# A change to a kernel

A Trainium2 kernel in Tile. Each change is traced through the code before it is run; then its result is given, and at the end why.

## The inputs

From the reference program:

~~~python
D_MODEL = 2048
BATCH = 1
SEQ = 512
DEPTH = 2
CHUNK = 64
Q_BLOCK = 128
N_A = DEPTH // 2
N_B = DEPTH - N_A
RWKV_HEAD = 64
RWKV_HEADS = D_MODEL // RWKV_HEAD
DECAY_LORA = max(32, int(round(1.8 * D_MODEL ** 0.5 / 32)) * 32)
AAA_LORA = max(32, int(round(1.8 * D_MODEL ** 0.5 / 32)) * 32)
GN_EPS = 64e-5
DIFF_HEADS = D_MODEL // 256
DIFF_HEAD_DIM = D_MODEL // DIFF_HEADS // 2
SUBLN_EPS = 1e-5
DEEPNORM_ALPHA = (2.0 * DEPTH) ** 0.25
DEEPNORM_BETA = (8.0 * DEPTH) ** -0.25
LN_EPS = 1e-5
kernel_name = "yoco_rwkv7_diffattn_deepnorm"
_drawn_inputs = setup_inputs
def setup_inputs(seed: int = 0) -> dict:
    key = jax.random.key(seed)
    ks = jax.random.split(key, 32)
    C, H, N, dh = D_MODEL, RWKV_HEADS, RWKV_HEAD, DIFF_HEAD_DIM
    f32 = jnp.float32
    nrm = lambda k, shape, s: jax.random.normal(k, shape, f32) * s
    return {
        "x": jax.random.normal(ks[0], (BATCH, SEQ, C), f32),
        "a_mu_proj": jax.random.uniform(ks[1], (N_A, 4, C), f32),
        "a_mu_lora": jax.random.uniform(ks[2], (N_A, 2, C), f32),
        "a_w_in": nrm(ks[3], (N_A, 4, C, C), C ** -0.5),
        "a_w0": jax.random.uniform(ks[4], (N_A, C), f32, -6.0, 0.0),
        "a_w1": nrm(ks[5], (N_A, C, DECAY_LORA), C ** -0.5),
        "a_w2": nrm(ks[6], (N_A, DECAY_LORA, C), 0.1 * DECAY_LORA ** -0.5),
        "a_a0": nrm(ks[7], (N_A, C), 0.5),
        "a_a1": nrm(ks[8], (N_A, C, AAA_LORA), C ** -0.5),
        "a_a2": nrm(ks[9], (N_A, AAA_LORA, C), 0.3 * AAA_LORA ** -0.5),
        "a_k_k": 0.85 + nrm(ks[10], (N_A, C), 0.05),
        "a_k_a": 1.0 + nrm(ks[11], (N_A, C), 0.05),
        "a_r_k": -0.04 + nrm(ks[12], (N_A, H, N), 0.1),
        "a_gn_g": 1.0 + nrm(ks[13], (N_A, C), 0.05),
        "a_gn_b": nrm(ks[14], (N_A, C), 0.01),
        "a_w_out": nrm(ks[15], (N_A, C, C), C ** -0.5 * DEEPNORM_BETA),
        "w_k_shared": nrm(ks[16], (C, C), C ** -0.5),
        "w_v_shared": nrm(ks[17], (C, C), C ** -0.5),
        "b_w_qg": nrm(ks[18], (N_B, C, 2 * C), C ** -0.5),
        "b_lambda": nrm(ks[19], (N_B, 4, dh), 0.1),
        "b_subln_g": 1.0 + nrm(ks[20], (N_B, 2 * dh), 0.05),
        "b_w_out": nrm(ks[21], (N_B, C, C), C ** -0.5 * DEEPNORM_BETA),
        "ln_g": 1.0 + nrm(ks[22], (DEPTH, C), 0.05),
        "ln_b": nrm(ks[23], (DEPTH, C), 0.01),
    }
def setup_inputs(seed=0):
    import zlib
    import numpy as np
    out = dict(_drawn_inputs(seed))
    spreads = {}
    factors = {'a_mu_lora': 5.817,
     'a_w1': 8.0,
     'a_w2': 8.0,
     'a_a1': 2.852,
     'a_a2': 2.835,
     'a_k_k': 7.453,
     'a_k_a': 6.206,
     'a_gn_g': 6.546,
     'a_gn_b': 25.435,
     'b_lambda': 8.0,
     'b_subln_g': 8.0,
     'ln_b': 3.693}
    for name, (base, spread) in spreads.items():
        noise = np.random.default_rng([zlib.crc32(name.encode()), seed]).standard_normal(out[name].shape)
        drawn = base * np.exp(spread * noise) if base else spread * noise
        out[name] = __import__('jax').numpy.asarray(drawn.astype(out[name].dtype))
    for name, factor in factors.items():
        out[name] = (out[name] * factor).astype(out[name].dtype)
    return out
~~~

## The kernel

This version passes the check below.

~~~python
import math
from contextlib import ExitStack
import numpy as np
import concourse.bass as bass
import concourse.tile as tile
from concourse import mybir
from concourse._compat import with_exitstack
F32 = mybir.dt.float32
F32R = mybir.dt.float32r
I32 = mybir.dt.int32
AF = mybir.ActivationFunctionType
ALU = mybir.AluOpType
AX = mybir.AxisListType
PSUM = bass.MemoryType.PSUM
DRAM = bass.MemoryType.DRAM
P = 128
C = 2048
T = 512
NT = C // P
HALF = 8
L = 64
NCH = T // L
NPAIR = NT
GRP = 4
LORA = 96
K0 = math.exp(-0.5)
ALPHA = (2.0 * 2) ** 0.25
LN_EPS = 1e-5
GN_EPS = 64e-5
SUBLN_EPS = 1e-5
NH = 8
WL = 3
DH = 128
SCALE = DH ** -0.5
LAM_INIT = 0.8 - 0.6 * math.exp(-0.3 * 1)
RSQRT_SEED = float(0x5F1FFFF9)
RS_C = -0.703952253 * 0.375
C_ID, C_ONE, C_OB, C_CEN, C_LE, C_LT, C_HS, C_SC, C_DIST = 0, 128, 256, 384, 512, 576, 640, 642, 1154
N_DIST = 128 + 256 + 384 + 512
N_CONST = C_DIST + N_DIST
VECS = ["mu0", "mu1", "mu2", "mu3", "ml0", "ml1", "w0", "a0", "kk", "ka", "rk", "gg", "gb", "lg0", "lg1", "lb0", "lb1"]
def const_table():
    t = np.zeros((P, N_CONST), np.float32)
    i = np.arange(P)
    same = (i[:, None] // L == i[None, :] // L).astype(np.float32)
    t[:, C_ID:C_ID + P] = np.eye(P)
    t[:, C_ONE:C_ONE + P] = 1.0
    t[:, C_OB:C_OB + P] = same
    t[:, C_CEN:C_CEN + P] = np.eye(P) - same / L
    j = (i % L)[:, None]
    s = np.arange(L)[None, :]
    t[:, C_LE:C_LE + L] = j <= s
    t[:, C_LT:C_LT + L] = j < s
    t[:, C_HS] = i < L
    t[:, C_HS + 1] = i >= L
    t[:, C_SC:C_SC + T] = (np.arange(T) % L != 0)[None, :]
    o = C_DIST
    for b in range(4):
        n = (b + 1) * P
        tq = b * P + i[:, None]
        tk = np.arange(n)[None, :]
        d = np.abs(tq - tk).astype(np.float32)
        d[(tk // L) > (tq // L)] = 1e30
        t[:, o:o + n] = d
        o += n
    return t
class Fill:
    def __init__(self):
        self.t, self.jobs = 0, []
    def add(self, job, delay=0):
        self.jobs.append([self.t + delay, job])
    def tick(self):
        self.t += 1
        for j in list(self.jobs):
            if j[0] <= self.t:
                try:
                    j[0] = self.t + next(j[1])
                except StopIteration:
                    self.jobs.remove(j)
    def drain(self):
        while self.jobs:
            self.tick()
@with_exitstack
def trunk(ctx, tc, xT, wts, vecs, w1, a1, wa2, lamb, subg, consts, outT):
    nc = tc.nc
    V, S, G = nc.vector, nc.scalar, nc.gpsimd
    fill = Fill()
    def mm(*args, **kw):
        tc.keep_in_program_order(nc.tensor.matmul(*args, **kw))
    def transpose(*args):
        tc.keep_in_program_order(nc.tensor.transpose(*args))
    def dma(dst, src):
        tc.keep_in_program_order(nc.sync.dma_start(dst, src))
    def dma_x(dst, src):
        tc.keep_in_program_order(G.dma_start(dst, src))
    const = ctx.enter_context(tc.tile_pool(name="const", bufs=1))
    dram = ctx.enter_context(tc.tile_pool(name="dram", bufs=1, space=DRAM))
    wp = ctx.enter_context(tc.tile_pool(name="wp", bufs=2))
    xa = ctx.enter_context(tc.tile_pool(name="xa", bufs=NT))
    ps_mm = ctx.enter_context(tc.tile_pool(name="ps_mm", bufs=2, space=PSUM))
    cst = const.tile([P, C_SC], F32, name="cst")
    ident = cst[:, C_ID:C_ID + P]
    ones = cst[:, C_ONE:C_ONE + P]
    onesb = cst[:, C_OB:C_OB + P]
    cen = cst[:, C_CEN:C_CEN + P]
    m_le = cst[:, C_LE:C_LE + L]
    m_lt = cst[:, C_LT:C_LT + L]
    hsel = cst[:, C_HS:C_HS + 2]
    vec = const.tile([P, len(VECS), NT], F32, name="vec")
    dma(vec, vecs)
    def vcol(name, m):
        k = VECS.index(name)
        return vec[:, k, m:m + 1]
    omu = const.tile([P, 6, NT], F32, name="omu")
    V.tensor_scalar(omu, vec[:, 0:6], -1.0, 1.0, ALU.mult, ALU.add)
    der = const.tile([P, 4, NT], F32, name="der")
    V.tensor_scalar_mul(der[:, 0], vec[:, VECS.index("w0")], 0.5)
    V.tensor_scalar_mul(der[:, 1], vec[:, VECS.index("a0")], 0.5)
    V.tensor_scalar_mul(der[:, 2], vec[:, VECS.index("ka")], 0.5)
    V.tensor_scalar(der[:, 3], vec[:, VECS.index("ka")], -0.5, 1.0, ALU.mult, ALU.add)
    blocks = [(wts[f"in{i}"], m) for i in range(4) for m in range(NT)] + [(wts["oa"], m) for m in range(NT)]
    order = []
    for h in range(NH):
        order += [(h, kind, e) for kind in ("kvqg" if h < NH - 2 else "kvq") for e in range(2)]
    order += [(h, "g", e) for h in (NH - 2, NH - 1) for e in range(2)]
    blocks += [(wts[kind], 2 * h + e) for h, kind, e in order]
    blocks += [(wts["ob"], m) for m in range(NT)]
    paired = [i * NT for i in range(4)] + [5 * NT]
    QT = 4
    quarters = []
    for b in range(len(blocks)):
        if b in paired:
            quarters += [(b + e, q) for q in range(4) for e in range(2)]
        elif b - 1 not in paired:
            quarters += [(b, q) for q in range(4)]
    halves = [(b, q // 2) for b, q in quarters if q % 2 == 0]
    raws, wparts, place = {}, {}, {bq: i for i, bq in enumerate(quarters)}
    loaded = [0]
    def w_load():
        if loaded[0] < len(halves):
            b, hf = halves[loaded[0]]
            loaded[0] += 1
            w, m = blocks[b]
            raws[b, hf] = wp.tile([P, HALF, P], F32, tag="wraw", name="wraw", bufs=WL)
            dma(raws[b, hf], w[m, :, hf * HALF:(hf + 1) * HALF, :])
    def w_split(i):
        if i < len(quarters):
            b, q = quarters[i]
            k = q % 2 * QT
            raw = raws[b, q // 2][:, k:k + QT]
            hi = wp.tile([P, QT, P], F32R, tag="whi", name="whi", bufs=3)
            lo = wp.tile([P, QT, P], F32R, tag="wlo", name="wlo", bufs=3)
            S.copy(hi, raw)
            V.tensor_sub(lo, raw, hi.bitcast(F32))
            wparts[b, q] = (hi, lo)
            if q % 2:
                w_load()
    at = [0]
    def step(ps, b, kt, xparts):
        k = kt % QT
        if k == 0:
            w_split(place[b, kt // QT] + 2)
        hi, lo = wparts[b, kt // QT]
        xh, xl = xparts[kt]
        mm(ps, lhsT=hi[:, k, :], rhs=xh, start=(kt == 0), stop=False)
        mm(ps, lhsT=hi[:, k, :], rhs=xl, start=False, stop=False)
        mm(ps, lhsT=lo[:, k, :], rhs=xh, start=False, stop=(kt == NT - 1))
    def product(xparts, after=None):
        ps = ps_mm.tile([P, T], F32, tag="mm", name="mm")
        for kt in range(NT):
            step(ps, at[0], kt, xparts)
            if after is not None:
                after(kt)
            fill.tick()
        at[0] += 1
        return ps
    def products(xparts, n, begin, end, make=None, after=None):
        first = 0
        if at[0] in paired:
            pss = [ps_mm.tile([P, T], F32, tag="mm", name="mm") for _ in range(2)]
            for e in range(2):
                begin(e)
            for kt in range(NT + 1):
                if make is not None:
                    make()
                if kt < NT:
                    step(pss[0], at[0], kt, xparts)
                    fill.tick()
                if kt == NT - 1:
                    end(0, pss[0])
                if kt:
                    step(pss[1], at[0] + 1, kt - 1, xparts)
                    fill.tick()
            end(1, pss[1])
            at[0] += 2
            first = 2
        for p in range(first, n):
            begin(p)
            end(p, product(xparts, after if p == n - 1 else None))
    def split(src, pool):
        hi = pool.tile([P, T], F32R, tag="xh", name="xh")
        lo = pool.tile([P, T], F32R, tag="xl", name="xl")
        S.copy(hi, src)
        V.tensor_sub(lo, src, hi.bitcast(F32))
        return hi, lo
    def rsqrt(src, pool, shape, tag, bufs=2, act=False):
        def t(n):
            return pool.tile(shape, F32, tag=tag + n, name="nr" + n, bufs=bufs)
        def square(dst, y, scale):
            if act:
                S.activation(dst, y, AF.Square, scale=scale)
            else:
                V.scalar_tensor_tensor(dst, y, scale * scale, y, ALU.mult, ALU.mult)
        y, u = t("y"), t("u")
        V.tensor_scalar(y.bitcast(I32), src.bitcast(I32), -0.5, RSQRT_SEED, ALU.mult, ALU.add)
        square(u, y, 1.0)
        V.tensor_mul(u, u, src)
        V.scalar_tensor_tensor(y, u, -2.38924456, y, ALU.add, ALU.mult)
        square(u, y, 0.703952253)
        V.tensor_mul(u, u, src)
        V.scalar_tensor_tensor(u, u, -10.0 / 3.0, u, ALU.add, ALU.mult)
        V.scalar_tensor_tensor(y, u, 5.0, y, ALU.add, ALU.mult)
        return y
    def x_tile(m, first=False):
        xt = pm.tile([P, T + 1], F32, tag="xin", name="xin", bufs=3)
        (dma if first else dma_x)(xt, xT[m])
        return xt
    def mix(xt, i, m, on_pool):
        sc, mu = omu[:, i, m:m + 1], vec[:, i, m:m + 1]
        xp = xt[:, 0:T]
        t = pm.tile([P, T], F32, tag="xm", name="xm", bufs=3)
        S.mul(t, xt[:, 1:T + 1], sc)
        if on_pool:
            G.tensor_scalar(xp, xp, mu, 0.0, ALU.mult, ALU.add)
            G.tensor_add(t, t, xp)
        else:
            V.scalar_tensor_tensor(t, xp, mu, t, ALU.mult, ALU.add)
        return t
    class Mixed:
        def __init__(self, i):
            self.i, self.parts, self.x = i, [], []
        def make(self):
            m = len(self.parts)
            while len(self.x) < min(m + 4, NT):
                self.x.append(x_tile(len(self.x), self.i == 0 and len(self.x) < 3))
            lo = xa.tile([P, T], F32R, tag="xl", name="xl")
            hi = xa.tile([P, T], F32R, tag="xh", name="xh")
            raw = mix(self.x[m], self.i, m, m % 3 == 2)
            S.copy(hi, raw)
            V.tensor_sub(lo, raw, hi.bitcast(F32))
            self.parts.append((hi, lo))
        def early(self, kt):
            if kt % 2 == 0:
                self.make()
        def late(self):
            if len(self.parts) < NT:
                self.make()
    def dtile(name, shape):
        return dram.tile(shape, F32, name=name)
    def dtiles(name, shape):
        return [dtile(f"{name}{p}", shape) for p in range(NPAIR)]
    d_r, d_y = (dtiles(n, [P, T]) for n in ("d_r", "d_y"))
    d_ar = dtiles("d_ar", [P, 2, T])
    d_be = dtiles("d_be", [P, NCH, P])
    d_kz = dtiles("d_kz", [P, 2 * T + NCH])
    d_rb = dtiles("d_rb", [P, NCH, L])
    NSYS = GRP * 2 * NCH
    H2 = L // 2
    d_at = [dtile(f"d_at{g}", [NSYS, L, L]) for g in range(NPAIR // GRP)]
    d_x = [dtile(f"d_x{g}", [NSYS, L, L]) for g in range(NPAIR // GRP)]
    d_xt = [dtile(f"d_xt{g}", [NSYS, H2, H2]) for g in range(NPAIR // GRP)]
    lo_, hi_ = slice(0, L), slice(L, P)
    HEADS = ((0, lo_), (1, hi_))
    done = set()
    def until(*keys):
        while not all(k in done for k in keys):
            yield 1
    def ch(t):
        return t.rearrange("p (c t) -> p c t", t=L)
    def over(m, shape):
        return m.rearrange("p (o t) -> p o t", o=1).broadcast_to(shape)
    ctxM = ExitStack()
    pm = ctxM.enter_context(tc.tile_pool(name="pm", bufs=1))
    ctx1 = ExitStack()
    p1 = ctx1.enter_context(tc.tile_pool(name="p1", bufs=1))
    ps_b = [ctx1.enter_context(tc.tile_pool(name="ps_k", bufs=6, space=PSUM))]
    def big():
        return ps_b[0].tile([P, T], F32, tag="big", name="big")
    h_w = p1.tile([LORA, T], F32, name="h_w")
    h_a = p1.tile([LORA, T], F32, name="h_a")
    scm = p1.tile([P, T], F32, name="scm")
    ctx0 = ExitStack()
    p0 = ctx0.enter_context(tc.tile_pool(name="p0", bufs=1, side="right"))
    w2t = {}
    def load_w2(p):
        w2s = p1.tile([LORA, 2, P], F32, tag="w2s", name="w2s", bufs=2)
        dma(w2s, wa2[:, :, p * P:(p + 1) * P])
        w2t[p] = w2s
    def low_rank():
        w1s = p0.tile([P, NT, LORA], F32, name="w1s")
        a1s = p0.tile([P, NT, LORA], F32, name="a1s")
        dma(w1s, w1)
        dma(a1s, a1)
        dma(scm, consts[:, C_SC:C_SC + T])
        yield 4
        ps_w = big()
        ps_a = big()
        for m in range(NT):
            xt = x_tile(m)
            yield 4
            tw = mix(xt, 4, m, False)
            ta = mix(xt, 5, m, True)
            yield 5
            mm(ps_w[:LORA], lhsT=w1s[:, m, :], rhs=tw, start=(m == 0), stop=(m == NT - 1))
            yield 1
            mm(ps_a[:LORA], lhsT=a1s[:, m, :], rhs=ta, start=(m == 0), stop=(m == NT - 1))
        S.activation(h_w, ps_w[:LORA], AF.Tanh)
        S.copy(h_a, ps_a[:LORA])
        done.add("lora")
    def store_r(p, rs):
        yield 3
        dma(d_r[p], rs)
        done.add(("r", p))
    for j in range(WL):
        if j == 2:
            dma(cst, consts[:, :C_SC])
        w_load()
        if j == 0:
            xr = Mixed(0)
            xr.make()
    w_split(0)
    w_split(1)
    xr.make()
    xr.make()
    xk = Mixed(1)
    fill.add(low_rank(), 34)
    def begin_r(p):
        if p == NPAIR - 2:
            load_w2(0)
    def end_r(p, ps):
        rs = p0.tile([P, T], F32, tag="rs", name="rs", bufs=2)
        S.copy(rs, ps)
        fill.add(store_r(p, rs))
    products(xr.parts, NPAIR, begin_r, end_r, xr.late, xk.early)
    while "lora" not in done or ("r", NPAIR - 1) not in done:
        fill.tick()
    ctx0.close()
    ctxI = ExitStack()
    inv = ctxI.enter_context(tc.tile_pool(name="inv", bufs=1, side="right"))
    bda = inv.tile([P, 4, P], F32, name="bda")
    bdx2 = inv.tile([P, 4, P], F32, name="bdx2")
    G.memset(bda, 0.0)
    G.memset(bdx2, 0.0)
    bd1 = [p1.tile([P, NCH, P], F32, name=f"bd1{i}") for i in range(2)]
    for t_ in bd1:
        G.memset(t_, 0.0)
    def t1(name, bufs=1):
        return p1.tile([P, T], F32, tag=name, name=name, bufs=bufs)
    pre = {}
    def decay(p):
        rt = t1("rt", 2)
        dma(rt, d_r[p])
        w2s = w2t.pop(p)
        yield 2
        if p + 1 < NPAIR:
            load_w2(p + 1)
        pw = big()
        mm(pw, lhsT=w2s[:, 0], rhs=h_w, start=True, stop=True)
        sg = t1("sg")
        S.activation(sg, pw, AF.Tanh, scale=0.5, bias=der[:, 0, p:p + 1])
        V.tensor_scalar(sg, sg, 0.5, 0.5, ALU.mult, ALU.add)
        cs = t1("cs")
        V.tensor_tensor_scan(cs, scm, sg, 0.0, ALU.mult, ALU.add)
        gx = p1.tile([P, NCH, L + 1], F32, tag="gx", name="gx", bufs=2)
        G.memset(gx[:, :, 0:1], 1.0)
        S.activation(gx[:, :, 1:L + 1], ch(cs), AF.Exp, scale=-K0)
        gi = t1("gi", 2)
        S.activation(gi, cs, AF.Exp, scale=K0)
        yield 3
        pa = big()
        mm(pa, lhsT=w2s[:, 1], rhs=h_a, start=True, stop=True)
        ta = t1("ta", 2)
        S.activation(ta, pa, AF.Tanh, scale=0.5, bias=der[:, 1, p:p + 1])
        kp = t1("kp", 2)
        S.activation(kp, ta, AF.Identity, scale=der[:, 2, p:p + 1], bias=der[:, 3, p:p + 1])
        AR = p1.tile([P, 2, T], F32, tag="AR1", name="AR1", bufs=2)
        V.tensor_mul(ch(AR[:, 1]), ch(rt), gx[:, :, 1:L + 1])
        kz = p1.tile([P, 2 * T + NCH], F32, tag="kz", name="kz", bufs=2)
        V.tensor_copy(kz[:, 2 * T:], gx[:, :, L:L + 1].rearrange("p c o -> p (c o)"))
        pre[p] = (rt, gx, gi, ta, kp, AR, kz)
    def phase1(p, ks):
        rt, gx, gi, ta, kp, AR, kz = pre.pop(p)
        sq = t1("sq")
        S.activation(sq, ks, AF.Square, scale=vcol("kk", p))
        V.tensor_mul(kp, ks, kp)
        yield 2
        pn = big()
        for b in range(4):
            mm(pn[:, 2 * b:2 * b + 2], lhsT=sq[:, b * P:(b + 1) * P], rhs=hsel, start=True, stop=True)
        nv = p1.tile([P, 8], F32, tag="nv", name="nv", bufs=2)
        V.tensor_scalar_max(nv, pn[:, 0:8], 1e-24)
        rn = rsqrt(nv, p1, [P, 8], "n8")
        rb = p1.tile([P, 8, L], F32, tag="rb", name="rb")
        S.mul(rb, rn.rearrange("p (b o) -> p b o", o=1).broadcast_to([P, 8, L]), RS_C)
        V.scalar_tensor_tensor(kz[:, T:2 * T], rt, vcol("rk", p), kp, ALU.mult, ALU.mult)
        yield 5
        bd = bd1[p % 2]
        pi = big()
        for b in range(4):
            mm(pi[:, b * P:(b + 1) * P], lhsT=rb[:, 2 * b:2 * b + 2, :].rearrange("p a b -> p (a b)"), rhs=ident,
               start=True, stop=True)
        kk = t1("kkn")
        V.scalar_tensor_tensor(kk, ks, vcol("kk", p), pi, ALU.mult, ALU.mult)
        V.tensor_mul(ch(AR[:, 0]), ch(kk), gx[:, :, 0:L])
        V.scalar_tensor_tensor(kk, ta, 1.0, kk, ALU.add, ALU.mult)
        for h, r in HEADS:
            V.scalar_tensor_tensor(bd[r, :, h * L:(h + 1) * L], ch(kk[r]), 0.5, ch(gi[r]), ALU.mult, ALU.mult)
        yield 5
        V.tensor_mul(kz[:, 0:T], kp, gi)
        dma(d_ar[p], AR)
        yield 1
        ab = p1.tile([P, 2, NCH, L], F32, tag="ab", name="ab", bufs=2)
        for q in range(2):
            cq = slice(q * 4, q * 4 + 4)
            pab = big()
            for i in range(4):
                c = q * 4 + i
                mm(pab[:, i * P:(i + 1) * P], lhsT=bd[:, c, :], rhs=AR[:, :, c * L:(c + 1) * L], start=True, stop=True)
            pv = pab.rearrange("p (c two t) -> p c two t", two=2, t=L)
            S.copy(ab[:, 0, cq], pv[:, :, 0])
            V.tensor_tensor(ab[:, 1, cq], pv[:, :, 1], over(m_le, [P, 4, L]), ALU.mult)
            yield 2
        dma(d_kz[p], kz)
        dma(d_be[p], bd)
        yield 3
        dma(d_rb[p], ab[:, 1])
        g, pl = p // GRP, p % GRP
        for h, r in HEADS:
            s0 = (pl * 2 + h) * NCH
            dma(d_at[g][s0:s0 + NCH].rearrange("c j t -> j c t"), ab[r, 0])
        done.add(("p1", p))
    NS = 4
    def solve(g):
        yield from until(("p1", g * GRP + GRP - 1))
        yield 6
        z = inv.tile([P, H2, H2], F32, tag="z", name="z")
        at_ = inv.tile([P, H2, H2], F32, tag="at", name="at")
        for b in range(2):
            q = slice(b * H2, (b + 1) * H2)
            dma(at_[b * NSYS:(b + 1) * NSYS], d_at[g][:, q, q])
        G.memset(z, 0.0)
        G.memset(z.rearrange("p i c -> p (i c)")[:, 0::H2 + 1], 1.0)
        yield 6
        E = G
        for j in range(H2 - 1):
            n = j + 1
            ni = H2 - 1 - j
            tm = inv.tile([P, 256], F32, tag="tm", name="tm")
            tv = tm[:, 0:ni * n].rearrange("p (i c) -> p i c", c=n)
            E.tensor_tensor(tv, z[:, j:j + 1, 0:n].broadcast_to([P, ni, n]),
                            at_[:, j, j + 1:H2].rearrange("p (i o) -> p i o", o=1).broadcast_to([P, ni, n]), ALU.mult)
            E.tensor_tensor(z[:, j + 1:H2, 0:n], z[:, j + 1:H2, 0:n], tv, ALU.subtract)
            yield 2
        zt = inv.tile([P, H2, H2], F32, tag="at", name="zt")
        V.tensor_copy(zt[NSYS:P], z[NSYS:P].rearrange("p i c -> p c i"))
        yield 8
        for b in range(2):
            q = slice(b * H2, (b + 1) * H2)
            dma(d_x[g][:, q, q], z[b * NSYS:(b + 1) * NSYS])
        dma(d_xt[g], zt[NSYS:P])
        done.add(("inv", g))
    def join(g):
        yield from until(("inv", g))
        yield 6
        def sets(ap):
            return ap.rearrange("(e s) j t -> s j e t", s=4)
        for pl in range(GRP):
            sy = slice(pl * 16, pl * 16 + 16)
            x1r = inv.tile([P, NS, H2], F32, tag="x1r", name="x1r")
            for s4 in range(4):
                r = slice(s4 * H2, (s4 + 1) * H2)
                dma(bda[r, :, r], sets(d_at[g][sy, 0:H2, H2:L])[s4])
                dma(bdx2[r, :, r], sets(d_xt[g][sy])[s4])
                dma(x1r[r], sets(d_x[g][sy, 0:H2, 0:H2])[s4])
            yield 10
            pw = big()
            for e in range(NS):
                mm(pw[:, e * H2:(e + 1) * H2], lhsT=bda[:, e, :], rhs=x1r[:, e, :], start=True, stop=True)
            wv = inv.tile([P, NS, H2], F32, tag="wv", name="wv")
            S.copy(wv, pw[:, 0:NS * H2].rearrange("p (e c) -> p e c", c=H2))
            yield 2
            px = big()
            for e in range(NS):
                mm(px[:, e * H2:(e + 1) * H2], lhsT=bdx2[:, e, :], rhs=wv[:, e, :], start=True, stop=True)
            xv = inv.tile([P, NS, H2], F32, tag="xv", name="xv")
            S.mul(xv, px[:, 0:NS * H2].rearrange("p (e c) -> p e c", c=H2), -1.0)
            yield 3
            for s4 in range(4):
                dma(sets(d_x[g][sy, H2:L, 0:H2])[s4], xv[s4 * H2:(s4 + 1) * H2])
            done.add(("x", g * GRP + pl))
        done.add(("solve", g))
    def each_group(f):
        for g in range(NPAIR // GRP):
            yield from f(g)
    fill.add(each_group(solve))
    fill.add(each_group(join))
    xv_ = Mixed(2)
    def begin_k(p):
        fill.add(decay(p), (8, 16, 9)[p] if p < 3 else 0)
    def end_k(p, ps):
        ks = t1("ks", 2)
        S.copy(ks, ps)
        fill.add(phase1(p, ks))
    products(xk.parts, NPAIR, begin_k, end_k, xk.late, xv_.early)
    ctx2 = ExitStack()
    p2 = None
    fixed, vts, lds, sts = {}, {}, {}, {}
    def open_p2():
        nonlocal p2, ps_u, ps_y
        ctx1.close()
        p2 = ctx2.enter_context(tc.tile_pool(name="p2", bufs=2, reuse_waits="tile"))
        ps_b[0] = ctx2.enter_context(tc.tile_pool(name="ps_b", bufs=3, space=PSUM))
        ps_u = ctx2.enter_context(tc.tile_pool(name="ps_u", bufs=2, space=PSUM))
        ps_y = ctx2.enter_context(tc.tile_pool(name="ps_y", bufs=1, space=PSUM))
        for nm in ("K", "X"):
            fixed[nm] = p2.tile([P, NCH, P], F32, name=f"bd{nm}", bufs=1)
            G.memset(fixed[nm], 0.0)
        for i in range(2):
            fixed[i] = p2.tile([P, 2, NCH, P], F32, name=f"qs{i}", bufs=1)
            G.memset(fixed[i], 0.0)
    ps_u = ps_y = None
    def load_b(p):
        yield from until(("p1", p))
        B = p2.tile([P, NCH, P], F32, tag="B", name="B", bufs=1)
        dma(B, d_be[p])
        lds[p] = [B]
    def load_k(p):
        for h, r in HEADS:
            dma(fixed["K"][r, :, (1 - h) * L:(2 - h) * L], ch(d_kz[p][r, 0:T]))
        yield 0
    def load_ar(p):
        AR = p2.tile([P, 2, T], F32, tag="AR", name="AR", bufs=1)
        dma(AR, d_ar[p])
        lds[p].append(AR)
        done.add(("ar", p))
        yield 0
    def load_x(p):
        yield from until(("x", p))
        X = fixed["X"]
        g, pl = p // GRP, p % GRP
        R = p2.tile([P, NCH, 2, L], F32, tag="R", name="R", bufs=1)
        bz = p2.tile([P, T], F32, tag="bz", name="bz", bufs=1)
        gls = p2.tile([P, NCH], F32, tag="gls", name="gls", bufs=3)
        dma(R[:, :, 1, :], d_rb[p])
        dma(bz, d_kz[p][:, T:2 * T])
        dma(gls, d_kz[p][:, 2 * T:])
        for h, r in HEADS:
            s0 = (pl * 2 + h) * NCH
            m_ = h * L + H2
            dma(X[h * L:m_, :, h * L:m_], d_x[g][s0:s0 + NCH, 0:H2, 0:H2].rearrange("c i e -> i c e"))
            dma(X[m_:(h + 1) * L, :, h * L:(h + 1) * L], d_x[g][s0:s0 + NCH, H2:L].rearrange("c i e -> i c e"))
        sts[p] = dict(R=R, bz=bz, gls=gls)
        done.add(("ldx", p))
    def start_loads(p, delay=0):
        for f in (load_b, load_ar, load_x, load_k):
            fill.add(f(p), delay)
    def phase2(p):
        yield from until(("v", p), ("ar", p), ("ldx", p))
        if p >= 2:
            yield from until(("chain", p - 2))
        (B, AR), vt, st = lds.pop(p), vts.pop(p), sts[p]
        R = st["R"]
        K, X, Q = fixed["K"], fixed["X"], fixed[p % 2]
        LAR = p2.tile([P, 2, 2, NCH, L], F32, tag="LAR", name="LAR")
        W = p2.tile([P, 2, NCH, 2, L], F32, tag="W", name="W")
        for h, r in HEADS:
            dma(LAR[r, h], d_ar[p][r].rearrange("p w (c t) -> p w c t", t=L))
        G.memset(W[lo_, 0, 0, 0], 0.0)
        G.memset(W[hi_, 1, 0, 0], 0.0)
        more = p + 1 < NPAIR
        for q in range(2):
            cq = slice(q * 4, q * 4 + 4)
            pt = big()
            for i in range(4):
                transpose(pt[:, i * P:(i + 1) * P], B[:, q * 4 + i, :], ident)
            ptv = pt.rearrange("p (c t) -> p c t", t=P)
            S.copy(R[lo_, cq, 0], ptv[lo_, :, 0:L])
            S.copy(R[hi_, cq, 0], ptv[hi_, :, L:P])
            yield 1
        if more:
            fill.add(load_b(p + 1), 3)
        for q in range(2):
            cq = slice(q * 4, q * 4 + 4)
            pk = big()
            for i in range(4):
                c = q * 4 + i
                mm(pk[:, i * P:(i + 1) * P], lhsT=K[:, c, :], rhs=AR[:, :, c * L:(c + 1) * L], start=True, stop=True)
            pkv = pk.rearrange("p (c two t) -> p c two t", two=2, t=L)
            for h, r in ((0, hi_), (1, lo_)):
                for w, msk in ((0, m_lt), (1, m_le)):
                    V.tensor_tensor(LAR[r, h, w, cq], pkv[r, :, w], over(msk[r], [L, 4, L]), ALU.mult)
            yield 2
        if more:
            fill.add(load_ar(p + 1), 3)
        pt = big()
        for c in range(NCH):
            cs = slice(c * L, (c + 1) * L)
            for h, r in ((0, hi_), (1, lo_)):
                mm(pt[r, cs], lhsT=vt[:, cs], rhs=cen[:, h * L:(h + 1) * L], start=True, stop=True)
            if c % 4 == 3:
                cq = slice(c - 3, c + 1)
                ptv = pt.rearrange("p (c o t) -> p c o t", t=L, o=1)[:, cq]
                S.copy(W[hi_, 0, cq], ptv[hi_].broadcast_to([L, 4, 2, L]))
                S.copy(W[lo_, 1, cq], ptv[lo_].broadcast_to([L, 4, 2, L]))
                yield 1
        for q in range(2):
            cq = slice(q * 4, q * 4 + 4)
            pt = big()
            for i in range(4):
                transpose(pt[:, i * P:(i + 1) * P], K[:, q * 4 + i, :], ident)
            ptv = pt.rearrange("p (c t) -> p c t", t=P)
            S.copy(Q[hi_, 0, cq, 0:L], ptv[hi_, :, 0:L])
            S.copy(Q[lo_, 1, cq, 0:L], ptv[lo_, :, L:P])
            yield 1
        if more:
            fill.add(load_k(p + 1), 3)
        for q in range(2):
            cq = slice(q * 4, q * 4 + 4)
            px = big()
            for i in range(4):
                c = q * 4 + i
                mm(px[:, i * P:(i + 1) * P], lhsT=X[:, c, :], rhs=R[:, c].rearrange("p a t -> p (a t)"), start=True, stop=True)
            pxv = px.rearrange("p (c t) -> p c t", t=P)
            S.mul(Q[lo_, 0, cq], pxv[lo_], -1.0)
            S.mul(Q[hi_, 1, cq], pxv[hi_], -1.0)
            yield 1 + (q == 0)
        pb_ = big()
        mm(pb_, lhsT=onesb, rhs=st["bz"], start=True, stop=True)
        bv = p2.tile([P, T], F32, tag="bv", name="bv")
        V.tensor_mul(bv, vt, pb_)
        if more:
            fill.add(load_x(p + 1), 3)
        st.update(W=W, Q=Q, bv=bv, LAR=LAR)
        yield 1
        done.add(("p2", p))
    def phases2():
        yield 8
        for p in range(NPAIR):
            yield from phase2(p)
    def chains():
        for p in range(NPAIR):
            yield from until(("p2", p))
            yield from chain(p)
            fill.add(post(p), 1)
    def chain(p):
        st = sts[p]
        W, LAR, Q, gls = st["W"], st["LAR"], st["Q"], st["gls"]
        py = ps_y.tile([P, T], F32, tag="y", name="y")
        for c in range(NCH):
            pu = ps_u.tile([P, T], F32, tag="u", name="u")
            for h, r in HEADS:
                mm(pu[r, 0:L], lhsT=LAR[:, h, 0, c], rhs=W[:, h, c, 0], start=True, stop=True)
            with tc.high_priority():
                S.copy(W[lo_, 0, c, 1], pu[lo_, 0:L])
                V.tensor_copy(W[hi_, 1, c, 1], pu[hi_, 0:L])
            cs = slice(c * L, (c + 1) * L)
            gl = gls[:, c:c + 1]
            if c + 1 < NCH:
                nl = p2.tile([P, L], F32, tag="nl", name="nl")
                for h, r in HEADS:
                    G.tensor_scalar(nl[r], W[r, h, c, 0], gl[r], 0.0, ALU.mult, ALU.add)
            yield 1
            if c + 1 < NCH:
                pm_ = ps_u.tile([P, T], F32, tag="u", name="u")
                for h, r in HEADS:
                    mm(pm_[r, 0:L], lhsT=Q[:, h, c, 0:L], rhs=W[:, h, c, 1], start=True, stop=True)
                with tc.high_priority():
                    for h, r in HEADS:
                        V.scalar_tensor_tensor(W[r, h, c + 1, 0], pm_[r, 0:L], gl[r], nl[r], ALU.mult, ALU.add)
            for h, r in HEADS:
                mm(py[r, cs], lhsT=W[:, h, c, 0], rhs=LAR[:, h, 1, c], start=True, stop=False)
                mm(py[r, cs], lhsT=W[:, h, c, 1], rhs=Q[:, h, c, L:P], start=False, stop=True)
            yield 1
        ys = p2.tile([P, T], F32, tag="ys", name="ys", bufs=1)
        S.copy(ys, py)
        st["ys"] = ys
        y2 = p2.tile([P, T], F32, tag="y2", name="y2", bufs=1)
        S.activation(y2, py, AF.Square)
        st["y2"] = y2
        done.add(("chain", p))
    def post(p):
        st = sts.pop(p)
        ys, y2, bv = st["ys"], st["y2"], st["bv"]
        yield 1
        pv = big()
        mm(pv, lhsT=onesb, rhs=y2, start=True, stop=True)
        V.tensor_scalar(y2, pv, 1.0 / L, GN_EPS, ALU.mult, ALU.add)
        rs = rsqrt(y2, p2, [P, T], "ng", 1, True)
        V.scalar_tensor_tensor(ys, ys, RS_C, rs, ALU.mult, ALU.mult)
        V.scalar_tensor_tensor(bv, ys, vcol("gg", p), bv, ALU.mult, ALU.add)
        yield 10
        dma(d_y[p], bv)
        done.add(("y", p))
    xg = Mixed(3)
    def begin_v(p):
        if p == 2:
            while ("p1", NPAIR - 1) not in done:
                fill.tick()
            open_p2()
            start_loads(0)
            fill.add(phases2())
            fill.add(chains())
    def end_v(p, ps):
        vts[p] = pm.tile([P, T], F32, tag="vt", name="vt", bufs=3)
        S.copy(vts[p], ps)
        done.add(("v", p))
    products(xv_.parts, NPAIR, begin_v, end_v, xv_.late, xg.early)
    while ("solve", NPAIR // GRP - 1) not in done:
        fill.tick()
    ctxI.close()
    ctxG = ExitStack()
    pg = ctxG.enter_context(tc.tile_pool(name="pg", bufs=2, side="right", reuse_waits="tile"))
    xb = None
    ths, oparts = {}, []
    def gates():
        for p in range(NPAIR):
            yield from until("xb", ("th", p))
            th = ths.pop(p)
            y = pg.tile([P, T], F32, tag="yl", name="yl")
            dma(y, d_y[p])
            yield 3
            V.scalar_tensor_tensor(y, y, vcol("gb", p), th, ALU.add, ALU.mult)
            hi = xb.tile([P, T], F32R, tag="xh", name="xh")
            lo = xb.tile([P, T], F32R, tag="xl", name="xl")
            S.mul(hi, y, 0.5)
            V.scalar_tensor_tensor(lo, y, 0.5, hi.bitcast(F32), ALU.mult, ALU.subtract)
            oparts.append((hi, lo))
            yield 1
    fill.add(gates())
    GL = 4
    def begin_g(p):
        nonlocal xb
        if p == GL:
            while ("y", NPAIR - 1) not in done:
                fill.tick()
            ctx2.close()
            ctxM.close()
            xb = ctx.enter_context(tc.tile_pool(name="xb", bufs=NT, reuse_waits="tile"))
            done.add("xb")
    def end_g(p, ps):
        th = pg.tile([P, T], F32, tag="th", name="th", bufs=GL + 1)
        S.activation(th, ps, AF.Tanh, scale=0.5)
        V.scalar_tensor_tensor(th, th, 1.0, ps, ALU.add, ALU.mult)
        ths[p] = th
        done.add(("th", p))
    products(xg.parts, NPAIR, begin_g, end_g, xg.late)
    fill.drain()
    ctxG.close()
    class Norm:
        def __init__(self, pool, psum):
            self.pool, self.psum, self.z, self.d_sb = pool, psum, [], None
        def t(self, tag, bufs=1):
            return self.pool.tile([P, T], F32, tag=tag, name=tag, bufs=bufs)
        def add(self, zt, m):
            if m == 0:
                pss = self.psum.tile([P, T], F32, tag="st", name="st")
                mm(pss, lhsT=ones, rhs=zt, start=True, stop=True)
                self.s = self.t("lns")
                S.mul(self.s, pss, 1.0 / P)
                V.tensor_sub(zt, zt, self.s)
                self.a1, self.a2 = zt, self.t("lna2")
                S.activation(self.a2, zt, AF.Square)
            elif m < NT - 1:
                q = self.t("lnq", 2)
                S.activation(q, zt, AF.Square)
                if m == 1:
                    a1 = self.t("lna1")
                    G.tensor_add(a1, self.a1, zt)
                    self.a1 = a1
                else:
                    G.tensor_add(self.a1, self.a1, zt)
                V.tensor_add(self.a2, self.a2, q)
            self.z.append(zt)
        def finish(self):
            last = self.z[-1]
            sq = self.t("lnq", 2)
            S.activation(sq, last, AF.Square)
            pt = self.psum.tile([P, T], F32, tag="st", name="st")
            for i, src in enumerate((self.a1, self.a2, last, sq)):
                for b in range(4):
                    mm(pt[:, i * 4 + b:i * 4 + b + 1], lhsT=src[:, b * P:(b + 1) * P], rhs=ones[:, 0:1],
                       start=True, stop=True)
            def c(n):
                return self.pool.tile([P, 4], F32, tag="lc" + n, name="lc" + n, bufs=1)
            mean, var, sq4 = c("m"), c("v"), c("s")
            V.tensor_scalar_mul(mean, pt[:, 0:4], 1.0 / C)
            V.tensor_scalar(var, pt[:, 4:8], 1.0 / C, LN_EPS, ALU.mult, ALU.add)
            V.scalar_tensor_tensor(mean, pt[:, 8:12], 1.0 / C, mean, ALU.mult, ALU.add)
            V.scalar_tensor_tensor(var, pt[:, 12:16], 1.0 / C, var, ALU.mult, ALU.add)
            V.tensor_mul(sq4, mean, mean)
            V.tensor_sub(var, var, sq4)
            q = rsqrt(var, self.pool, [P, 4], "nl", 1)
            V.scalar_tensor_tensor(mean, mean, RS_C, q, ALU.mult, ALU.mult)
            out = []
            for i, src in enumerate((q, mean)):
                wide = self.t(f"lw{i}")
                v3 = wide.rearrange("p (b t) -> p b t", t=P)
                b3 = src.rearrange("p (b o) -> p b o", o=1).broadcast_to([P, 4, P])
                if i == 0:
                    V.tensor_scalar_mul(v3, b3, RS_C)
                else:
                    S.copy(v3, b3)
                po = self.psum.tile([P, T], F32, tag=f"so{i}", name="so", bufs=1)
                for b in range(4):
                    mm(po[:, b * P:(b + 1) * P], lhsT=wide[:, b * P:(b + 1) * P], rhs=ident, start=True, stop=True)
                out.append(po)
            self.q, self.d = out
        def apply(self, out, z, bias, gain, ngain, on_pool):
            if on_pool:
                if self.d_sb is None:
                    self.d_sb = self.t("lnd")
                    S.copy(self.d_sb, self.d)
                V.tensor_mul(out, z, self.q)
                G.tensor_sub(out, out, self.d_sb)
                S.activation(out, out, AF.Identity, scale=gain, bias=bias)
            else:
                e = self.t("lne", 4)
                S.activation(e, self.d, AF.Identity, scale=ngain, bias=bias)
                V.tensor_mul(out, z, self.q)
                V.scalar_tensor_tensor(out, out, gain, e, ALU.mult, ALU.add)
    ctxL = ExitStack()
    pl_ = ctxL.enter_context(tc.tile_pool(name="pl", bufs=2, reuse_waits="tile"))
    ps_l = ctxL.enter_context(tc.tile_pool(name="ps_l", bufs=2, space=PSUM))
    ln = Norm(pl_, ps_l)
    lt = const.tile([P, 4], F32, name="lt")
    dma(lt, lamb)
    sgt = const.tile([P, 2], F32, name="sgt")
    dma(sgt, subg)
    nlam = const.tile([P, 1], F32, name="nlam")
    def lam():
        V.tensor_scalar_mul(sgt, sgt, 0.5 * (1.0 - LAM_INIT) * RS_C)
        lp = const.tile([P, 2], F32, name="lp")
        V.tensor_mul(lp[:, 0:1], lt[:, 0:1], lt[:, 1:2])
        V.tensor_mul(lp[:, 1:2], lt[:, 2:3], lt[:, 3:4])
        yield 8
        plm = ps_l.tile([P, T], F32, tag="st", name="st")
        mm(plm[:, 0:2], lhsT=ones, rhs=lp, start=True, stop=True)
        S.activation(lp, plm[:, 0:2], AF.Exp)
        V.tensor_sub(nlam, lp[:, 1:2], lp[:, 0:1])
        V.tensor_scalar_add(nlam, nlam, -LAM_INIT)
    fill.add(lam(), 32)
    ngain = const.tile([P, 2, NT], F32, name="ngain")
    k = VECS.index("lg0")
    V.tensor_scalar_mul(ngain, vec[:, k:k + 2], -1.0)
    def resid1(m):
        xt = pl_.tile([P, T], F32, tag="xin", name="xin", bufs=3)
        dma_x(xt, xT[m][:, 1:T + 1])
        yield 6
        if m:
            S.mul(xt, xt, ALPHA)
            G.tensor_sub(xt, xt, ln.s)
        res[m] = xt
    res = {}
    def end_oa(m, ps):
        zf = xa.tile([P, T], F32, tag="xl", name="zt")
        if m == 0:
            V.scalar_tensor_tensor(zf, res[m], ALPHA, ps, ALU.mult, ALU.add)
        else:
            V.tensor_add(zf, res[m], ps)
        ln.add(zf, m)
    products(oparts, NT, lambda m: fill.add(resid1(m), 2), end_oa)
    ln.finish()
    x1 = []
    for m in range(NT):
        t = pl_.tile([P, T], F32, tag="x1t", name="x1t", bufs=6)
        ln.apply(t, ln.z[m], vcol("lb0", m), vcol("lg0", m), ngain[:, 0, m:m + 1], m > 0)
        x1.append(split(t, xa))
    ctxL.close()
    ctxB = ExitStack()
    pb = ctxB.enter_context(tc.tile_pool(name="pb", bufs=2, reuse_waits="tile"))
    ps_s = ctxB.enter_context(tc.tile_pool(name="ps_s", bufs=2, space=PSUM))
    ps_t = ctxB.enter_context(tc.tile_pool(name="ps_t", bufs=2, space=PSUM))
    ps_o = ctxB.enter_context(tc.tile_pool(name="ps_o", bufs=2, space=PSUM))
    dist = pb.tile([P, N_DIST], F32, name="dist", bufs=1)
    dma(dist, consts[:, C_DIST:C_DIST + N_DIST])
    heads = {}
    oparts2 = []
    def attention(h):
        hd = heads[h]
        bias = dist
        ratio = 2.0 ** (-8.0 / NH)
        G.tensor_scalar_mul(bias, dist, -ratio if h == 0 else ratio)
        osb = pb.tile([P, 4, 2 * DH], F32, tag="osb", name="osb", bufs=2)
        ssq = pb.tile([P, 4], F32, tag="ssq", name="ssq")
        vtm = pb.tile([P, 4, 2, P], F32, tag="vtm", name="vtm", bufs=1)
        yield 2
        for e in range(2):
            pt = ps_t.tile([P, T], F32, tag="t", name="t")
            for b in range(4):
                transpose(pt[:, b * P:(b + 1) * P], hd["v"][e][:, b * P:(b + 1) * P], ident)
            S.copy(vtm[:, :, e, :], pt.rearrange("p (b t) -> p b t", t=P))
            yield 1
        done.add(("vtm", h))
        def block(b, off):
            n = (b + 1) * P
            pj, zj = [], []
            for j in range(2):
                pss = ps_s.tile([P, T], F32, tag="s", name="s")
                mm(pss[:, :n], lhsT=hd["q"][j][:, b * P:(b + 1) * P], rhs=hd["k"][j][:, :n], start=True, stop=True)
                sc = pb.tile([P, T], F32, tag=f"sc{j}", name="sc")
                V.scalar_tensor_tensor(sc[:, :n], pss[:, :n], SCALE, bias[:, off:off + n], ALU.mult, ALU.add)
                mx = pb.tile([P, 1], F32, tag="mx", name="mx")
                V.tensor_reduce(mx, sc[:, :n], axis=AX.X, op=ALU.max, negate=True)
                zz = pb.tile([P, 1], F32, tag=f"zz{j}", name="zz")
                S.activation(sc[:, :n], sc[:, :n], AF.Exp, bias=mx, accum_out=zz)
                V.reciprocal(zz, zz)
                pj.append(sc)
                zj.append(zz)
                yield 2
            V.tensor_mul(zj[1], zj[1], nlam)
            V.tensor_scalar_mul(pj[1][:, :n], pj[1][:, :n], zj[1])
            V.scalar_tensor_tensor(pj[0][:, :n], pj[0][:, :n], zj[0], pj[1][:, :n], ALU.mult, ALU.add)
            yield 8
            pt = ps_t.tile([P, T], F32, tag="t", name="t")
            for e in range(b + 1):
                transpose(pt[:, e * P:(e + 1) * P], pj[0][:, e * P:(e + 1) * P], ident)
            at_ = pb.tile([P, T], F32, tag="at", name="at", bufs=1)
            S.copy(at_[:, :n], pt[:, :n])
            yield 3
            po = ps_o.tile([P, T], F32, tag="o", name="o")
            for e in range(b + 1):
                mm(po[:, 0:2 * DH], lhsT=at_[:, e * P:(e + 1) * P], rhs=vtm[:, e].rearrange("p a d -> p (a d)"),
                   start=(e == 0), stop=(e == b))
            S.copy(osb[:, b, :], po[:, 0:2 * DH])
            S.activation(pj[1][:, 0:2 * DH], po[:, 0:2 * DH], AF.Square, accum_out=ssq[:, b:b + 1])
            done.add(("blk", h, b))
        off = 0
        for b in range(4):
            fill.add(block(b, off))
            off += (b + 1) * P
            yield 8
        yield from until(*[("blk", h, b) for b in range(4)])
        V.tensor_scalar(ssq, ssq, 1.0 / (2 * DH), SUBLN_EPS, ALU.mult, ALU.add)
        rr = rsqrt(ssq, pb, [P, 4], "n4")
        for b in range(4):
            S.mul(osb[:, b, :], osb[:, b, :], rr[:, b:b + 1])
        yield 8
        yield from until(("g", h))
        for e in range(2):
            pt = ps_o.tile([P, T], F32, tag="o", name="o")
            for b in range(4):
                transpose(pt[:, b * P:(b + 1) * P], osb[:, b, e * DH:(e + 1) * DH], ident)
            gt = hd["gt"][e]
            V.scalar_tensor_tensor(gt, pt, sgt[:, e:e + 1], gt, ALU.mult, ALU.mult)
            oparts2.append(split(gt, xb))
            yield 1
        done.add(("att", h))
    def end_b(i, ps):
        h, kind, e = order[i]
        hd = heads.setdefault(h, {"k": [], "v": [], "q": [], "gt": []})
        if kind == "g":
            th = pb.tile([P, T], F32, tag=f"gt{e}", name="gt", bufs=1)
            S.activation(th, ps, AF.Tanh, scale=0.5)
            V.scalar_tensor_tensor(th, th, 1.0, ps, ALU.add, ALU.mult)
            hd["gt"].append(th)
            if e == 1:
                done.add(("g", h))
        else:
            t = pb.tile([P, T], F32, tag=f"{kind}{e}", name=f"t{kind}", bufs=2 if kind != "v" else 1)
            S.copy(t, ps)
            hd[kind].append(t)
            if kind == "q" and e == 1:
                fill.add(attention(h))
    products(x1, len(order), lambda i: None, end_b)
    fill.drain()
    ctxB.close()
    pl_ = ctx.enter_context(tc.tile_pool(name="pl2", bufs=2, reuse_waits="tile"))
    ps_l = ctx.enter_context(tc.tile_pool(name="ps_l2", bufs=2, space=PSUM))
    ln = Norm(pl_, ps_l)
    res = {}
    def resid2(m):
        xh, xl = x1[m]
        r = pl_.tile([P, T], F32, tag="rs", name="rs", bufs=3)
        yield 6
        if m:
            V.scalar_tensor_tensor(r, xl.bitcast(F32), ALPHA, ln.s, ALU.mult, ALU.subtract)
        else:
            V.tensor_scalar_mul(r, xl.bitcast(F32), ALPHA)
        V.scalar_tensor_tensor(r, xh.bitcast(F32), ALPHA, r, ALU.mult, ALU.add)
        res[m] = r
    def end_ob(m, ps):
        zt = xa.tile([P, T], F32, tag="xl", name="zt")
        V.tensor_add(zt, res[m], ps)
        ln.add(zt, m)
    products(oparts2, NT, lambda m: fill.add(resid2(m), 2), end_ob)
    ln.finish()
    for m in range(NT):
        zt = ln.z[m]
        ln.apply(zt, zt, vcol("lb1", m), vcol("lg1", m), ngain[:, 1, m:m + 1], m % 3 != 0)
        dma(outT[m], zt)
def _layout(inp):
    a = {k: np.asarray(v) for k, v in inp.items()}
    def wt(w):
        return np.ascontiguousarray(w.reshape(NT, P, NT, P).transpose(2, 1, 0, 3))
    def cols(v):
        return v.reshape(NT, P).T
    d = {}
    xT = a["x"][0].T
    d["xT"] = np.ascontiguousarray(np.concatenate([np.zeros((C, 1), xT.dtype), xT], 1).reshape(NT, P, T + 1))
    for i in range(4):
        d[f"w_in{i}"] = wt(a["a_w_in"][0, i])
    d["w_oa"] = wt(a["a_w_out"][0])
    d["w_k"] = wt(a["w_k_shared"])
    d["w_v"] = wt(a["w_v_shared"])
    d["w_q"] = wt(a["b_w_qg"][0][:, :C])
    d["w_g"] = wt(a["b_w_qg"][0][:, C:])
    d["w_ob"] = wt(a["b_w_out"][0])
    vv = [a["a_mu_proj"][0, i] for i in range(4)] + [a["a_mu_lora"][0, i] for i in range(2)]
    vv += [a["a_w0"][0], a["a_a0"][0], a["a_k_k"][0], a["a_k_a"][0], a["a_r_k"][0].reshape(-1), a["a_gn_g"][0],
           a["a_gn_b"][0], a["ln_g"][0], a["ln_g"][1], a["ln_b"][0], a["ln_b"][1]]
    d["vecs"] = np.ascontiguousarray(np.stack([cols(v) for v in vv], 1))
    for n in ("w1", "a1"):
        d[n] = np.ascontiguousarray(a["a_" + n][0].reshape(NT, P, LORA).transpose(1, 0, 2))
    d["wa2"] = np.ascontiguousarray(np.stack([a["a_w2"][0], a["a_a2"][0]], 1))
    d["lamb"] = np.ascontiguousarray(a["b_lambda"][0].T)
    d["subg"] = np.ascontiguousarray(a["b_subln_g"][0].reshape(2, P).T)
    d["consts"] = const_table()
    return d
def _build(tc, ap, outT):
    wts = {k[2:]: v for k, v in ap.items() if k.startswith("w_")}
    trunk(tc, ap["xT"], wts, ap["vecs"], ap["w1"], ap["a1"], ap["wa2"], ap["lamb"], ap["subg"], ap["consts"], outT)
def kernel(**inputs):
    import concourse.bacc as bacc
    from concourse.bass_utils import run_bass_kernel_spmd
    arrs = _layout(inputs)
    nc = bacc.Bacc("TRN2", target_bir_lowering=False, num_devices=1)
    ap = {k: nc.dram_tensor(f"in_{k}", v.shape, mybir.dt.from_np(v.dtype), kind="ExternalInput").ap()
          for k, v in arrs.items()}
    outT = nc.dram_tensor("outT", (NT, P, T), F32, kind="ExternalOutput").ap()
    with tile.TileContext(nc, schedule_with_timeline_sim=True) as tc:
        _build(tc, ap, outT)
    r = run_bass_kernel_spmd(nc, [{f"in_{k}": v for k, v in arrs.items()}], core_ids=[0])
    o = r.results[0]["outT"]
    return np.ascontiguousarray(o.reshape(C, T).T).reshape(1, T, C)
~~~

## The check

Each version is built for the chip and then run in the instruction-level simulator with its race detector on. The run must end, and the outputs must be finite and agree with the reference within bounds. A version can fail by a data race, a semaphore race, a deadlock, NaN or inf, wrong values, a read of memory that it has not written, or a refusal by the build. The simulator fills memory that was never written with NaN and refuses most reads of bytes that still belong to an earlier tile. Tile gives a tile its slot at its first write; tiles of one tag take their slots in the order in which the code first writes them, while other ready work may be reordered; a deadlock over slots is found when the kernel is built. The race detector takes semaphore waits and drains, with what follows from them, as order. Queue order serves between TensorE's matmuls and transposes, except in the row-tile case below; on another engine it does not order a compute instruction's write after an earlier compute instruction's read, whatever the distance. It also counts as data races, when nothing orders them, two engines on one PSUM bank and 32-partition quadrant, reads included; two matmuls from different row tiles of one tiling mode into one bank and quadrant; and two Pool instructions in which different Q7 cores both read or both write the same 16 partitions, the cores being counted from each operand's start partition. A wait on an engine's compute instruction covers its earlier compute instructions. Most reads of SBUF or PSUM bytes last written under another tensor's name are refused, padding included.

## Change 1, to the kernel above

~~~diff
--- before.py
+++ after.py
@@ -142,7 +142,7 @@
             loaded[0] += 1
             w, m = blocks[b]
             raws[b, hf] = wp.tile([P, HALF, P], F32, tag="wraw", name="wraw", bufs=WL)
-            dma(raws[b, hf], w[m, :, hf * HALF:(hf + 1) * HALF, :])
+            S.dma_start(raws[b, hf], w[m, :, hf * HALF:(hf + 1) * HALF, :])
     def w_split(i):
         if i < len(quarters):
             b, q = quarters[i]
@@ -595,11 +595,13 @@
             for i in range(4):
                 c = q * 4 + i
                 mm(pk[:, i * P:(i + 1) * P], lhsT=K[:, c, :], rhs=AR[:, :, c * L:(c + 1) * L], start=True, stop=True)
+                if i == 1:
+                    yield 1
             pkv = pk.rearrange("p (c two t) -> p c two t", two=2, t=L)
             for h, r in ((0, hi_), (1, lo_)):
                 for w, msk in ((0, m_lt), (1, m_le)):
                     V.tensor_tensor(LAR[r, h, w, cq], pkv[r, :, w], over(msk[r], [L, 4, L]), ALU.mult)
-            yield 2
+            yield 1
         if more:
             fill.add(load_ar(p + 1), 3)
         pt = big()
@@ -630,10 +632,12 @@
             for i in range(4):
                 c = q * 4 + i
                 mm(px[:, i * P:(i + 1) * P], lhsT=X[:, c, :], rhs=R[:, c].rearrange("p a t -> p (a t)"), start=True, stop=True)
+                if i == 1:
+                    yield 1
             pxv = px.rearrange("p (c t) -> p c t", t=P)
             S.mul(Q[lo_, 0, cq], pxv[lo_], -1.0)
             S.mul(Q[hi_, 1, cq], pxv[hi_], -1.0)
-            yield 1 + (q == 0)
+            yield 1
         pb_ = big()
         mm(pb_, lhsT=onesb, rhs=st["bz"], start=True, stop=True)
         bv = p2.tile([P, T], F32, tag="bv", name="bv")
@@ -662,7 +666,7 @@
                 mm(pu[r, 0:L], lhsT=LAR[:, h, 0, c], rhs=W[:, h, c, 0], start=True, stop=True)
             with tc.high_priority():
                 S.copy(W[lo_, 0, c, 1], pu[lo_, 0:L])
-                V.tensor_copy(W[hi_, 1, c, 1], pu[hi_, 0:L])
+                S.copy(W[hi_, 1, c, 1], pu[hi_, 0:L])
             cs = slice(c * L, (c + 1) * L)
             gl = gls[:, c:c + 1]
             if c + 1 < NCH:
~~~

### Trace

1. The diff, hunk by hunk.
   - `w_load`: the load into `raws[b, hf]` (tag `wraw`, 3 slots, [128, 8, 128] fp32) moves from the sync queue, inside `keep_in_program_order`, to the scalar queue, outside it.
   - `phase2`, K product: a `yield 1` after the second of four matmuls into `pk` (pool `ps_b`, tag `big`, 3 banks); the closing `yield 2` becomes `yield 1`.
   - `phase2`, X product: the same for `px`; `yield 1 + (q == 0)` becomes `yield 1`.
   - `chain`: the copy of `pu[hi_, 0:L]` into `W[hi_, 1, c, 1]` moves from VectorE to ScalarE.

2. Weight load, legality. `S.dma_start` is issued from ACT, which the Trainium skill's DMA page lists as an HWDGE issuer. Source and destination are both fp32, so there is no cast, and there is no transpose. The descriptors number 128 partitions times one 4 KiB run, far under 65,535 per engine.

3. Weight load, slots. `w_split(i)` with odd q calls `w_load()` after `S.copy(hi, raw)` and `V.tensor_sub(lo, raw, ...)`. Three loads are made at the start. `w_split(0)` reads half 0 quarter 0; `w_split(1)` reads (b+1, 0), since block 0 is paired. Quarter order there is (0,0),(1,0),(0,1),(1,1),(0,2)...; halves come from the even q: (0,0),(1,0),(0,1),(1,1). `w_split(2)` finishes half (0,0) and then issues load 3, which takes slot 0. Its earlier readers are the copies and subtractions of quarters 0 and 2, all already written in the code. Tile waits for their release.

4. Could the ACT queue deadlock on that? Load 3 on ACT waits for VectorE's `tensor_sub` of quarter 2, which waits for the ACT copy `hi` before it. `lo` takes a `wlo` slot of 3, freed by matmuls of quarter i-3. `step` calls `w_split(place+2)` at k == 0 of quarter place, so quarter i-3 = place-1 has its matmuls already written. Those matmuls need x parts and PSUM, whose ACT work is written earlier. Every wait points backwards in code order. Without the pin the DMA may be reordered among ready work only; same-tag first writes keep code order. A ready DMA placed early has its slot free already. No cycle follows.

5. Does the load race with anything in DRAM? `w[m, ...]` is an external input that nothing writes. Do consumers rely on the sync queue's order? `S.copy(hi, raw)` depends on the tile write and Tile gives it a semaphore. Three loads in flight are covered by Tile's tick tracking. This closes.

6. K product yield. During the pause other jobs run, among them `chain(p-1)`, `post`, and `load_*` jobs. Which share `big`? `post` takes one `pv = big()`. `pk` stays live across the pause, with two matmuls left. Slots are 3. If `post` takes `pv` in the pause, its matmul and the V read are both written in the same resumption, so it frees without `pk`. `phase1` is over by then: `begin_v(2)` waits for ("p1", 15) before `open_p2`.
   `join` also calls `big()`, twice per pair: `pw` and `px`, each consumed by an S instruction before its yield. So at most one `big` is half-written, that of `phase2`, as `phases2` is sequential. Third-later allocation over `pk`: can three `big` tiles be written in one tick of the pause? `fill.tick` resumes each job once per tick; `join` takes one, `post` one (possibly two with overlapping posts, but chain finishes one pair per about 16 ticks and a post takes its `big` at once).

7. Correcting the count: the pause `yield 1` makes the job due at the next tick, so the jobs after it in this tick and before it in the next run. `join` is earlier in the list than `phases2`, `post` later. At most `join` one and `post` one: `pk` + 2 = 3 tiles, which fit 3 banks with no reuse of `pk`'s slot. Closed even at the worst case.

8. Do operands change in the pause? K is rewritten only by `load_k(p+1)`, added after the transposes of K. AR is rewritten by `load_ar(p+1)`, added after the q loop. `lds.pop(p)` already took AR. X and R are rewritten by `load_x(p+1)`, added after `pb_`. `load_b(p+1)`, added before the K loop with delay 3, writes B only, already transposed.

   Its `lds[p+1] = [B]` must precede `load_ar`'s `lds[p].append(AR)`. `load_b` is added before K loop at t with delay 3; K loop ticks were 2+2 = 4 and are now 1+1+1+1 = 4. `load_ar` comes with delay 3 at t+4, so at t+7. Unchanged. X loop ticks were 2+1 = 3 and are now 1+1+1+1 = 4, one tick longer; only `load_x` and ("p2", p) shift.

9. Does one tick more disturb `chain`? `chains` waits `until(("p2", p))`, and `phase2(p)` waits for ("chain", p-2), where Q = `fixed[p % 2]` was last read. In the X loop's pause `chain(p-1)` uses the other Q, and W, LAR have 2 buffers. `bv` has 2 buffers: `bv(p)` is written after ("chain", p-2) but possibly before `post(p-2)` has finished?

10. `post(p-2)` is added with delay 1 after chain p-2, yields 1, then does its last `bv` computation, then yields 10 and only then writes `dma(d_y[p], bv)`. `bv(p)` is safe if it comes in the code after that DMA, otherwise slot reuse waits on an instruction written later. `phase2(p)` resumes at least one tick after chain p-2 and spends 2+4+2+2+4+... = 14 ticks before `bv`; post's DMA is at about 1+1+10 = 12 ticks. The old total was 13; the new is longer, so the margin grows. `ys`, `y2` (1 buffer) are per chain and far apart.

11. `chain` hunk. ACT may read and write here: PSUM fp32 source on partitions 64-127, SBUF fp32 destination on the same partitions. Both copies now run on one engine, in disjoint partitions. The old pair had ACT on quadrants 0-1 and V on 2-3 of the same bank; now a single reader. Next, `V.scalar_tensor_tensor(W[r, h, c + 1, 0], pm_...)` touches other columns. The matmul writing `pm_` reads `W[:, h, c, 1]` for h = 0, 1: partitions lo of h=1 and hi of h=0 come from phase2's `broadcast_to([L, 4, 2, L])`, the other halves from these two copies. Coverage and values are unchanged.

12. PSUM row tiles: `pu[r, 0:L]` uses K = 128, so only column tiles; unchanged by the split loops. The `pk` and `px` matmuls each have `start=True, stop=True` over their own 128 columns, so clearing bits mid-bank loses no sum, also with other matmuls between.

13. Space: no tile is added or enlarged. The ACT queue's in-order load costs time only.

14. Weighing: no fault was met. The riskiest new access is the ACT-issued write into a reused `wraw` slot; `w_load()` standing after both readers in `w_split` closes it. Next is `pk` held over a pause with 3 `big` banks, closed by the one-tick count of step 7. The forecast is a pass, with residual doubt on slot cycles from the unpinned ACT DMA.

Verdict before the run: it passes the check (chance of passing: 82 in 100).

### Result

The version deadlocked.

~~~text
DeadlockException: Deadlock detected!
Tile W_9996 (needed by I-9999, InstMemset from kernel.py::578) is waiting for a slot of tag 'W' (without tag= or offset=, a tile's tag is its name) of pool 'p2' (bufs=2); all of that tag's slots are held by W_9166, W_9601.
Tile vt_9573 (needed by I-9574, InstTensorCopy from kernel.py::719) is waiting for a slot of tag 'vt' (without tag= or offset=, a tile's tag is its name) of pool 'pm' (bufs=3); all of that tag's slots are held by vt_8570, vt_8904, vt_9205.
Tile whi_9649 (needed by I-9651, InstTensorCopy from kernel.py::153) is waiting for a slot of tag 'whi' (without tag= or offset=, a tile's tag is its name) of pool 'wp' (bufs=3); all of that tag's slots are held by whi_9411, whi_9484, whi_9591.
Tile wraw_9653 (needed by I-9654, InstDMACopy from kernel.py::145) is waiting for a slot of tag 'wraw' (without tag= or offset=, a tile's tag is its name) of pool 'wp' (bufs=3); all of that tag's slots are held by wraw_9127, wraw_9306, wraw_9595.
Tile mm_9580 (needed by I-9655, InstMatmult from kernel.py::89) is waiting for a slot of tag 'mm' (without tag= or offset=, a tile's tag is its name) of pool 'ps_mm' (bufs=2); all of that tag's slots are held by mm_9207, mm_9579.
Tile AR_9842 (needed by I-9843, InstDMACopy from kernel.py::93) is waiting for a slot of tag 'AR' (without tag= or offset=, a tile's tag is its name) of pool 'p2' (bufs=1); all of that tag's slots are held by AR_9409.
If the tiles on a line above must be live at the same time, raise bufs= for their tag or give some of them another tag.
  line 1044, in kernel: with tile.TileContext(nc, schedule_with_timeline_sim=True) as tc:
~~~

## Trying a fix

`mm_9580` waits for `mm_9207`, the bank of the last v product. The copy I-9574 frees that bank, but it needs a slot for `vt_9573`, pair 15. The oldest holder, `vt_8570`, is pair 12, last read by `bv` in `phase2(12)`. Matmuls keep program order, so `bv`'s matmul must be written before I-9655, after tick 226 counted from `begin_v(2)`. Step 8's longer X loop (4 ticks, was 3) stretches the period from 17 to 18, since `load_x` follows `bv` by 3. Start 9+12*17=213 becomes 225, and `bv` moves from 226 to 239. The X loop's fourth tick set it off. A repair must put `bv` back at start+13. Shortening `load_x`'s delay by one gives 227, still late. The K loop still takes 4 ticks.

~~~diff
--- before.py
+++ after.py
@@ -638,5 +638,6 @@
             S.mul(Q[lo_, 0, cq], pxv[lo_], -1.0)
             S.mul(Q[hi_, 1, cq], pxv[hi_], -1.0)
-            yield 1
+            if q == 0:
+                yield 1
         pb_ = big()
         mm(pb_, lhsT=onesb, rhs=st["bz"], start=True, stop=True)
~~~

The X loop keeps both pauses and takes 3 ticks again, so `bv` of pair 12 returns to tick 226, ahead of I-9655, with no tick to spare, as in the passing kernel. The second half of `px` and `pb_` now share one resumption; `px` has its readers written before `pb_` is allocated, so 3 `big` banks suffice. What remains is the unpinned ACT load and the moved copy, which the deadlock may have hidden. Chance of passing: 86 in 100.

The patched version passed the check.

The run confirms that writing `pb_` and `bv` in the resumption of the second X half removes the deadlock; the patched version was not run on a chip. The patch cures the fault for the check and gives up only the tick before `pb_`, keeping both pauses. "A repair must put `bv` back at start+13" is too strong: by the same count, a period of 16 ticks with `bv` at start+14 gives 9+12*16+14=215, before tick 226. The ACT load and copy were not tested alone.

## Why change 1 failed

The rule comes from the code and the slot rules of the check: pinned matmuls keep program order, so the matmul that the last read of a `vt` slot waits on, here the one into `pb_`, has to be written before the first matmul whose PSUM bank depends on that slot. With `bufs=3`, pair 15 needs the slot of pair 12. Before the change, a period of 17 ticks just met this, although a V product takes 16.

On a chip. The build stops while the instructions are being ordered, so no program exists and nothing reaches a chip.

The trace in hindsight. Step 8 went wrong: "one tick longer; only `load_x` and ("p2", p) shift". It found the extra tick but left `pb_` and `bv` out of what shifts and assumed that the shift stayed within one pair. `phase2(p + 1)` starts on ("ldx", p + 1), so the tick recurs for every pair. `vt` has `bufs=3` and is refilled every 16 ticks by `end_v`; multiplying the period by the pairs and comparing the last read with the start of the G pair would have shown the fault. No step visited `vt`.

Step 4's "Every wait points backwards in code order" is false: the matmuls need PSUM, and its slot waits for `S.copy(vts[p], ps)`, which waits for a `vt` read written later. Its claim that quarter i-3 "has its matmuls already written" also fails in the paired products, where `pss[1]` runs one `kt` behind `pss[0]`; that one is harmless, since the matmuls of quarter i-3 still to come, and those pinned before them, do not need quarter i.

Step 6's "one pair per about 16 ticks" is the length of a chain, not its period: the loads allowed 17 before and 18 after. Its bound on overlapping posts still holds. Step 10 compared only with `post`, where a longer phase adds margin, and did not ask what a longer phase delays. Step 14 left its doubt on the ACT DMA, which the patched version keeps and which passed.

To carry over. When a change alters the ticks of a job that runs once per pair beside products of fixed tick length, recompute the job's period including the waits that start the next pair, multiply it by the pairs, and compare with the buffers it consumes and the next pinned matmul that needs a slot.
